# A change to a kernel

A Trainium2 kernel in raw Bass. Each change is traced through the code before it is run; then its result is given, and at the end why.

## The inputs

From the reference program:

~~~python
D_MODEL = 1024
BATCH = 1
SEQ = 1024
DEPTH = 1
N_MIXERS = 3
PLE_DIM = 256
EPS = 1e-6
ATTN_HEADS = 16
ATTN_KV_HEADS = 4
ATTN_HEAD_DIM = 64
WINDOW = 128
ATTN_BLOCK = 128
CONV_WIDTH = 31
SSM_EXPAND = 2
SSM_D_INNER = SSM_EXPAND * D_MODEL
SSM_HEAD_DIM = 64
SSM_HEADS = SSM_D_INNER // SSM_HEAD_DIM
SSM_GROUPS = 8
SSM_STATE = 128
SSM_CONV = 4
SSM_CHUNK = 128
MLP_HIDDEN = 4 * D_MODEL
kernel_name = "hybrid_swa_conformer_ssd_trunk"
~~~

The reference program's inputs, by name, type and shape:

~~~text
x: float32 [1, 1024, 1024]
p: float32 [1, 1, 1024, 256]
mix_norm_g: float32 [1, 1024]
mlp_norm_g: float32 [1, 1024]
ple_norm_g: float32 [1, 1024]
a_wqkv: float32 [1, 1024, 1536]
a_q_norm_g: float32 [1, 64]
a_k_norm_g: float32 [1, 64]
a_sinks: float32 [1, 16]
a_wo: float32 [1, 1024, 1024]
b_w_pw1: float32 [0, 1024, 2048]
b_b_pw1: float32 [0, 2048]
b_w_dw: float32 [0, 31, 1024]
b_b_dw: float32 [0, 1024]
b_ln_g: float32 [0, 1024]
b_ln_b: float32 [0, 1024]
b_w_pw2: float32 [0, 1024, 1024]
b_b_pw2: float32 [0, 1024]
c_w_in: float32 [0, 1024, 6176]
c_w_conv: float32 [0, 4, 4096]
c_b_conv: float32 [0, 4096]
c_dt_bias: float32 [0, 32]
c_A_log: float32 [0, 32]
c_D: float32 [0, 32]
c_norm_g: float32 [0, 2048]
c_w_out: float32 [0, 2048, 1024]
m_w1: float32 [1, 1024, 4096]
m_w2: float32 [1, 4096, 1024]
ple_w_proj: float32 [1, 256, 1024]
ple_w_gate: float32 [1, 1024, 1024]
~~~

## The kernel

This version passes the check below. Parts that the changes do not touch are left out, as marked.

~~~python
from contextlib import ExitStack
import concourse.bass as bass
from concourse import mybir
F32 = mybir.dt.float32
F32R = mybir.dt.float32r
ALU = mybir.AluOpType
ACT = mybir.ActivationFunctionType
AX = mybir.AxisListType
P = 128
BANK = 512
EPS = 1e-6
WO_DVE, WO_POOL = (0, 1, 4, 5, 6, 7), (2, 3)
# ... lines 13 to 30 left out
def trunk_layer(nc, x, p, mix_g, mlp_g, ple_g, wqkv, gq, gk, sinks, wo, w1, w2, w_proj, w_gate, out):
    T, D = x.shape
    HD = gq.shape[0]
    H = sinks.shape[0]
    QKV = wqkv.shape[1]
    KV = (QKV // HD - H) // 2
    G = H // KV
    NB = T // P
    KT = D // P
# ... lines 40 to 44 left out
    assert (KT, NB, G, KV, HD, NG, PT, NC) == (8, 8, 4, 4, 64, 8, 2, 2)
# ... lines 46 to 56 left out
    with ExitStack() as ctx:
        def sem(name):
            return ctx.enter_context(nc.semaphore(name))
# ... lines 60 to 69 left out
        wo_raw = sb("wo_raw", [P, KT, D], F32)
# ... lines 71 to 75 left out
        gain = sb("gain", [P, D], F32)
        ident = sb("ident", [P, P], F32)
        gq_s = sb("gq_s", [P, 1], F32)
# ... lines 79 to 93 left out
        columns = sb("columns", [P, KT + 2], F32)
        mix_col, gq_col, gk_col = columns[:, 0:KT], columns[:, KT:KT + 1], columns[:, KT + 1:KT + 2]
# ... lines 96 to 98 left out
        xT = sb("xT", [P, 2, KT, P], F32R, in_a)
        kn = sb("kn", [P, 2 * KV * HD], F32, in_a)
        qn = sb("qn", [P, H * HD], F32, in_a)
        qT = sb("qT", [P, H, P], F32R, in_a)
        kT = sb("kT", [P, 2, KV, 2, P], F32R, in_a)
        vnext = sb("vnext", [P, KV * HD], F32, in_a)
        vz = sb("vz", [P, 2, 2, (2 * KV + 1) * HD], F32R, in_a)
# ... lines 106 to 114 left out
        uT_f = sb("uT_f", [P, 2, KT, T], F32, first_uT)
        first_uT.close()
        uT = sb("uT", [P, 2, KT, T], F32R, in_b)
# ... lines 118 to 127 left out
        heads = {"k": kn[:], "q0": qn[:, 0:H // 2 * HD], "q8": qn[:, H // 2 * HD:H * HD]}
        wq_q = WA[:].rearrange("p (s k n) -> p s k n", s=2, k=KT)
        wq_kv = WB[:].rearrange("p (s k n) -> p s k n", s=2, k=KT)
        wo_s = WA[:].rearrange("p (s k n) -> p s k n", s=2, k=KT)
        w1_s = WB[:].rearrange("p (s k n) -> p s k n", s=2, k=KT)
        w2_s = WA[:, 0:8192].rearrange("p (s k n) -> p s k n", s=2, k=MT)
        hid = WA[:, 8192:16384].rearrange("p (s k n) -> p s k n", s=2, k=MT)
        g1_s = WA[:, 0:8192].rearrange("p (s k n) -> p s k n", s=2, k=KT)
        wp_s = WA[:, 8192:12288].rearrange("p (s k n) -> p s k n", s=2, k=PT)
        eT = WA[:, 12288:16384].rearrange("p (s k n) -> p s k n", s=2, k=PT)
        pair = [ctx.enter_context(nc.psum_tensor(f"pair{i}", [P, 2, BANK], F32)) for i in range(4)]
        ps = [pair[i // 2][:, i % 2, :] for i in range(8)]
# ... lines 140 to 147 left out
        z_buf = {"z11": xr[:], "z21": RES[:, 4, :], "z12": RES[:, 5, :], "z22": RES[:, 6, :],
                 "m1": RES[:, 7, :], "m2": hn[:], "m5": gain[:]}
# ... lines 150 to 198 left out
            return uT[:, s, 4 * k0 + 2 * which:4 * k0 + 2 * which + 2, n0 * BANK:(n0 + 1) * BANK]
        def unit(t, what):
            return raw2[unit_of[t, what] % R2].rearrange("p (k n) -> p k n", k=2)
        posts = [(j, m, i) for j in range(len(PRODUCTS)) for m in range(4) for i in range(len(PRODUCTS[j][4]))]
        def post_tile(n):
            j, m, i = posts[n]
            r, c, op = PRODUCTS[j][4][i]
            return 4 * r + m, c, op
        def posts_until(j):
            return sum(1 for x in posts if x[0] <= j)
        pv_bank = ps[7]
        proj_bank = {"k": ps[0], "q0": ps[1], "q8": ps[0]}
        score_bank = (ps[2], ps[3])
        pT_bank = (ps[4], ps[5])
        tr_bank = (ps[6], ps[1])
        consts_in = sem("consts_in")
        gain_in = sem("gain_in")
        x_in = sem("x_in")
        row_moved = [sem(f"row_moved{i}") for i in range(8)]
        ring_in = [sem(f"ring_in{i}") for i in range(2)]
        emb_in = sem("emb_in")
        out_done = sem("out_done")
        ident_ready = sem("ident_ready")
        ident_zero = sem("ident_zero")
        half_ready = sem("half_ready")
        zeros_ready = sem("zeros_ready")
        dist_step = sem("dist_step")
        bias_first = sem("bias_first")
        bias_full = sem("bias_full")
        scales_ready = sem("scales_ready")
        w_hi = sem("w_hi")
        w_split = sem("w_split")
        wb_in = [sem(f"wb_in{k}") for k in range(KT)]
        wo_hi = sem("wo_hi")
        wo_lo = sem("wo_lo")
        wo_lo_pool = sem("wo_lo_pool")
        x_squared = sem("x_squared")
        x_var = sem("x_var")
        x_rstd = sem("x_rstd")
        x_eps = sem("x_eps")
        gain_zero = sem("gain_zero")
        mix_turned = sem("mix_turned")
        mix_ready = sem("mix_ready")
        xT_done = sem("xT_done")
        xT_hi = sem("xT_hi")
        xT_ready = sem("xT_ready")
        projected = {X: sem(f"{X}_projected") for X in PARTS}
        squared = {X: sem(f"{X}_squared") for X in PARTS}
        summed = {X: sem(f"{X}_summed") for X in PARTS}
        var_ready = {X: sem(f"{X}_var_ready") for X in PARTS}
        rstd_ready = {X: sem(f"{X}_rstd_ready") for X in PARTS}
        normed = {X: sem(f"{X}_normed") for X in PARTS}
        turned = {X: sem(f"{X}_turned") for X in PARTS}
        T_hi = {X: sem(f"{X}_T_hi") for X in PARTS}
        T_ready = {X: sem(f"{X}_T_ready") for X in PARTS}
        k_shifted = sem("k_shifted")
        v_staged = sem("v_staged")
        v_shifted = sem("v_shifted")
        v_hi = sem("v_hi")
        v_ready = sem("v_ready")
        scores_ready = sem("scores_ready")
        biased = sem("biased")
        nmax_ready = sem("nmax_ready")
        sink_placed = sem("sink_placed")
        exps_done = sem("exps_done")
        rden_ready = sem("rden_ready")
        probs_ready = sem("probs_ready")
        probs_turned = sem("probs_turned")
        pT_hi = sem("pT_hi")
        pT_ready = sem("pT_ready")
        pv_done = sem("pv_done")
        attended = sem("attended")
        oT_hi = sem("oT_hi")
        oT_ready = sem("oT_ready")
        wo_half = sem("wo_half")
        xr_in = sem("xr_in")
        h_added = sem("h_added")
        h_squared = sem("h_squared")
        h_var = sem("h_var")
        h_rstd = sem("h_rstd")
        hn_ready = sem("hn_ready")
        uT_done = sem("uT_done")
# ... lines 281 to 338 left out
                    "proj": lambda: wp_s[:, s, k, :]}[kind]()
        def wqkv_in(u):
            return (ring_in[u - 8] if u in (8, 9) else row_moved[u % 10], 16)
        def raw_wqkv(u):
            return (ring[:, u - 8, :] if u in (8, 9) else RES[:, u % 10, :]).rearrange("p (k n) -> p k n", k=2)
        def shaped(raw, like):
            return raw if len(like.shape) == 2 else raw.rearrange("p (k n) -> p k n", k=like.shape[1])
        def pos(r):
            return (r % 2) * 2 + r // 2
        turn_bank = {"q0": ps[1], "q8": ps[6]}
        def q_rows(odd, s):
            return slice(HD, P) if odd != (s == LO) else slice(0, HD)
        def q_heads(X, odd):
            at = 0 if X == "q0" else H // 2
            return slice(at + odd, at + H // 2, 2)
        def out_bank(b, odd, c):
            return ps[6] if isinstance(b, int) and (b, c) == (1, 0) else ps[2 * odd + c]
        def half_done(b, hf):
            if isinstance(b, int) and b < 2:
                return {(0, 0): 1, (1, 0): 2, (0, 1): 3, (1, 1): 4}[b, hf]
            return 2 * b + hf + 1
        def b_banks(odd):
            return (ps[6], ps[7]) if odd else (ps[4], ps[5])
        def d_banks(odd):
            return (ps[2], ps[3]) if odd else (ps[0], ps[1])
        @block.sync
        def _(sp):
            def load_x(b):
                sp.wait_ge(xT_done, 2 * b)
                sp.wait_ge(x_squared, b)
                sp.dma_start(xb[:], x[bass.ds(b * P, P), :]).then_inc(x_in, 16)
            sp.dma_start(xb[:], x[0:P, :]).then_inc(x_in, 16)
            for u in range(U_W1):
                if u >= 10:
                    sp.wait_ge(w_split, u - 10 + 1)
                col = (2 * BANK, 0, BANK)[u // 4]
                sp.dma_start(raw_wqkv(u),
                             rows_of(wqkv, u % 4, col, BANK)).then_inc(*wqkv_in(u))
# ... lines 377 to 383 stand in the diff
                sp.dma_start(wo_raw[:, k, :], wo[k * P:(k + 1) * P, :]).then_inc(wb_in[k], 16)
            def load_residual(b):
                sp.wait_ge(h_added, 2 * b)
                sp.dma_start(xr[:], x[bass.ds(b * P, P), :]).then_inc(xr_in, 16)
            for k in range(4):
                if k >= 2:
                    sp.wait_ge(w_split, U_W1 + k - 1)
                else:
                    sp.wait_ge(w_split, U_W1)
                sp.dma_start(ring[:, k % 2, :].rearrange("p (k n) -> p k n", k=2),
                             rows_of(w1, k, 0, BANK)).then_inc(ring_in[k % 2], 16)
                if k == 1:
                    sp.wait_ge(biased, H * NB)
                    sp.dma_start(xr[:], x[0:P, :]).then_inc(xr_in, 16)
                    load_residual(1)
            def spill_h(b):
                sp.wait_ge(h_added, 2 * b + 2)
                sp.dma_start(h_kept[b], RES[:, b, :]).then_inc(row_moved[b], 16)
            spill_h(0)
            for b in range(2, NB):
                load_residual(b)
                spill_h(b - 1)
            spill_h(NB - 1)
            def load_w1(g):
                for h in range(2):
                    sp.dma_start(raw_w1(g, h), w1[4 * h * P:4 * (h + 1) * P, g * BANK:(g + 1) * BANK]
                                 .rearrange("(k p) n -> p k n", p=P)).then_inc(w1_in[g % 2], 16)
            def spill(z, g):
                sp.dma_start(hid_kept[SPILLED.index(z), g], z_buf[z]).then_inc(spilled[z], 16)
            sp.wait_ge(hn_ready, 4)
            for b in range(4):
                sp.wait_ge(row_moved[b], row_kept(b))
            load_w1(1)
            sp.wait_ge(z_squared, 2)
            spill("z11", 0)
            sp.wait_ge(z_squared, 8)
            spill("z22", 0)
            sp.wait_ge(z_ready, 8)
# ... lines 422 to 465 left out
                    at = g * BANK + r * 2 * P
                    src = w2[at:at + 2 * P, c * BANK:(c + 1) * BANK].rearrange("(k p) n -> p k n", p=P)
                sp.dma_start(unit(t, what), src).then_inc(raw2_in[n % R2], 16)
            for n in range(len(units)):
                load_unit(n)
                if units[n] == (4, 1):
                    load_w2(0)
                    load_w2(1)
                if units[n] == (7, 1):
                    sp.wait_ge(hid_ready, 4)
                    sp.wait_ge(spilled["m1"], 16 * LAST)
                    sp.wait_ge(spilled["m6"], 16 * LAST)
                    sp.wait_ge(spilled["m7"], 16 * LAST)
                    for b in (4, 5, 6, 7, 0, 1, 2, 3):
                        sp.dma_start(RES[:, b, :], h_kept[b]).then_inc(h_back, 16)
                    sp.wait_ge(spilled["m5"], 16 * LAST)
                    sp.dma_start(gain[:], ple_g.partition_broadcast(P)).then_inc(gain_in, 16)
                if units[n] == (9, 1):
                    load_w2(2)
                    load_w2(3)
            sp.wait_ge(op_ready, 2 * STEPS)
            sp.dma_start(emb[:], p.rearrange("(b p) n -> p b n", p=P)).then_inc(emb_in, 16)
            for k in range(4):
                sp.wait_ge(w_split, U_GATE0 + k - 1)
                sp.dma_start(ring[:, k % 2, :].rearrange("p (k n) -> p k n", k=2),
                             rows_of(w_gate, k, 0, BANK)).then_inc(ring_in[k % 2], 16)
            for k in range(PT):
                sp.wait_ge(w_split, U_PROJ + k - 1)
                sp.dma_start(ring[:, k % 2, :], w_proj[k * P:(k + 1) * P, :]).then_inc(ring_in[k % 2], 16)
            for k in range(4):
                sp.wait_ge(w_split, U_GATE1 + k - 1)
                sp.dma_start(ring[:, k % 2, :].rearrange("p (k n) -> p k n", k=2),
                             rows_of(w_gate, k, BANK, BANK)).then_inc(ring_in[k % 2], 16)
            for s in range(NB * NC):
                c, b = s // NB, s % NB
                sp.wait_ge(out_ready, s + 1)
                sp.dma_start(out[b * P:(b + 1) * P, c * BANK:(c + 1) * BANK],
                             RES[:, b, c * BANK:(c + 1) * BANK]).then_inc(out_done, 16)
# ... lines 504 to 510 stand in the diff
            pool.affine_select(out=ident[:], in_=ident[:], compare_op=ALU.not_equal, fill=1.0,
                               base=0, pattern=[[-1, P]], channel_multiplier=1).then_inc(ident_ready, 1)
            pool.wait_ge(half_ready, 1)
            def row_norm(squares, var_sem, rstd_sem, b):
                stand(pool, squares, b + 1)
                pool.tensor_scalar(row_var[:], row_ssq[:], 1.0 / D, EPS, ALU.mult, ALU.add).then_inc(var_sem, 1)
                pool.wait_ge(var_sem, b + 1)
                pool.tensor_tensor(row_rstd[:], row_var[:], half[:, 0:1], ALU.pow).then_inc(rstd_sem, 1)
            def x_norm(b):
                stand(pool, x_squared, b + 1)
                pool.tensor_scalar(row_var[:], row_ssq[:], 1.0 / D, EPS, ALU.mult, ALU.add).then_inc(x_var, 1)
                pool.wait_ge(x_var, b + 1)
                pool.tensor_tensor(row_rstd[:], row_var[:], half[:, 0:1], ALU.pow).then_inc(x_rstd, 1)
                pool.tensor_scalar(row_eps[:], row_var[:], EPS, 1.0, ALU.mult, ALU.mult).then_inc(x_eps, 1)
                stand(pool, x_eps, b + 1)
            def head_norm(X, b):
                stand(pool, summed[X], b + 1)
                pool.tensor_scalar(var[X][:], ssq[X][:], 1.0 / HD, row_eps[:], ALU.mult, ALU.add).then_inc(var_ready[X], 1)
                pool.wait_ge(var_ready[X], b + 1)
                pool.tensor_tensor(rstd[X][:], var[X][:], half[:, 0:NH[X]], ALU.pow).then_inc(rstd_ready[X], 1)
            pool.memset(vz[:].bitcast(F32), 0.0).then_inc(zeros_ready, 1)
            pool.memset(kT[:].bitcast(F32), 0.0).then_inc(zeros_ready, 1)
            pool.iota(dist[:], pattern=[[-1, 2 * P]], base=P, channel_multiplier=1,
                      allow_small_or_imprecise_dtypes=True).then_inc(dist_step, 1)
            pool.wait_ge(dist_step, 1)
            pool.affine_select(out=dist[:], in_=dist[:], compare_op=ALU.is_ge, fill=-1e3 * MASKED,
                               base=P, pattern=[[-1, 2 * P]], channel_multiplier=1).then_inc(dist_step, 1)
            pool.wait_ge(dist_step, 2)
            pool.affine_select(out=dist[:], in_=dist[:], compare_op=ALU.is_ge, fill=-1e3 * MASKED,
                               base=-1, pattern=[[1, 2 * P]], channel_multiplier=-1).then_inc(dist_step, 1)
            pool.wait_ge(dist_step, 3)
            def bias_of(h, cols, ready):
                slope = 2.0 ** (-8.0 * (h + 1) / H)
                pool.tensor_scalar(bias[:, h, cols], dist[:, cols], -slope, 1.0, ALU.mult, ALU.mult).then_inc(ready, 1)
            pool.memset(bias[:, :, 0:P], MASKED).then_inc(bias_first, 1)
            x_norm(0)
            for h in range(H):
                if h == 4:
                    head_norm("k", 0)
# ... lines 550 to 552 left out
            def copy(to, what):
                return pool.tensor_scalar(to, what.bitcast(F32), 1.0, 1.0, ALU.mult, ALU.mult)
# ... lines 555 to 565 left out
            def place_sinks(n, j):
# ... lines 567 to 569 left out
                pool.tensor_scalar(probs[:, i, :, 2 * P], sink[:, G * j:G * j + G], 1.0, 1.0, ALU.mult,
                                   ALU.mult).then_inc(sink_placed, 1)
# ... lines 572 to 617 left out
        def _(act):
            def hi_unit(u, kind, k, free=()):
                for s, v in free:
                    wait(act, s, v)
                if isinstance(u, int) and u < U_W1:
                    act.wait_ge(mix_ready, 1)
                    act.wait_ge(wqkv_in(u)[0], 16 * (u // 10 + 1))
                    for i in range(2):
                        last_half = nc.scalar.activation(split_to(kind, k, HI)[:, i, :], raw_wqkv(u)[:, i, :], ACT.Copy,
                                                         scale=mix_col[:, 2 * k + i:2 * k + i + 1])
# ... lines 628 to 647 left out
            def part_squares(X, b):
# ... lines 649 to 660 left out
                cols = NH[X] * HD
                nc.scalar.activation(kn[:, 0:cols], proj_bank[X][:, 0:cols], ACT.Square).then_inc(squared[X], 1)
            def stage_v(b):
# ... lines 664 to 666 left out
                nc.scalar.activation(vnext[:], ps[0][:, KV * HD:2 * KV * HD], ACT.Copy,
                                     scale=row_rstd[:]).then_inc(v_staged, 1)
            def values(slot, s):
                return vz[:, slot, s, HD:(2 * KV + 1) * HD].rearrange("p (v a d) -> p v a d", v=KV, a=2)[:, :, 0, :]
# ... lines 671 to 677 left out
            def k_hi_part(b):
# ... lines 679 to 682 left out
                nc.scalar.activation(kT[:, HI, :, 1, :], ps[6][:].rearrange("p (a n) -> p a n", a=KV),
                                     ACT.Copy, scale=gk_col).then_inc(T_hi["k"], 1)
            def q_hi_part(X, b, odd):
# ... lines 686 to 688 left out
                nc.scalar.activation(qT[rows, q_heads(X, odd), :], turn_bank[X][rows, :].rearrange("p (a n) -> p a n", a=G),
                                     ACT.Copy, scale=gq_s[rows, :]).then_inc(T_hi[X], 1)
            def exps(n, j):
# ... lines 692 to 694 left out
                for r in range(G):
                    row = probs[:, i, r, 0:2 * P + 1]
                    ex = nc.scalar.activation(row, row, ACT.Exp, bias=nmax[:, i, r:r + 1],
# ... lines 698 to 745 left out
                        q_hi_part("q0", n + 1, 1)
                    if last:
                        last_part(n, j)
                        continue
                    if j == 1:
                        q_hi_part("q8", n, 0)
                        q_hi_part("q8", n, 1)
                    exps(n, j)
                    if j == 1 and not last:
                        part_squares("q0", n + 1)
                    if j == 2 and not last:
                        part_squares("k", n + 1)
                        stage_v(n + 1)
                    if j == 3 and not last:
                        k_hi_part(n + 1)
                    if not (first and j < 2):
                        attention_out(*before(n, j, 2))
                    if not (first and j < 1):
                        pT_hi_part(t - 1)
                    if j == 1:
                        v_hi_part(n)
                    if j == 0 and not last:
                        x_squares(n + 1)
                    if isinstance(n, int) and n == NB - 2 and j == 1:
                        oT_hi_half(0, 0)
                        oT_hi_half(0, 1)
            def oT_hi_half(b, hf):
                if isinstance(b, int) and b < 3:
                    act.wait_ge(xT_done, 2 * NB)
                    act.wait_ge(x_squared, NB)
                    act.wait_ge(attended, GROUPS * (b + 1))
                else:
                    act.wait_ge(attended, NB * GROUPS)
                if isinstance(b, int):
                    if b > 0:
                        act.wait_ge(wo_half, half_done(b - 1, hf))
                else:
                    act.wait_ge(wo_half, 2 * b + (hf - 1))
                src = RES[:].rearrange("p b n -> p (b n)")[:, bass.ds(b * D + hf * BANK, BANK)]
# ... lines 785 to 792 stand in the diff
            xT_hi_half(0, 0)
            xT_hi_half(0, 1)
            hi_unit(0, "kv", 0)
            hi_unit(1, "kv", 1)
            hi_unit(2, "kv", 2)
            hi_unit(3, "kv", 3)
            x_squares(0)
            hi_unit(4, "q0", 0)
            hi_unit(5, "q0", 1)
            part_squares("k", 0)
            stage_v(0)
            hi_unit(6, "q0", 2)
            hi_unit(7, "q0", 3)
            act.wait_ge(scales_ready, 1)
            k_hi_part(0)
            hi_unit(8, "q8", 0)
            hi_unit(9, "q8", 1)
            part_squares("q0", 0)
            hi_unit(10, "q8", 2)
            hi_unit(11, "q8", 3)
            q_hi_part("q0", 0, 0)
            q_hi_part("q0", 0, 1)
            body(0, first=True)
            with act.Fori(1, NB - 2) as n:
                body(n)
            body(NB - 2)
            body(NB - 1, last=True)
            attention_out(NB - 1, GROUPS - 2)
            pT_hi_part(NB * GROUPS - 1)
            oT_hi_half(1, 1)
            oT_hi_half(2, 0)
            attention_out(NB - 1, GROUPS - 1)
            oT_hi_half(2, 1)
            def h_squares(b, summed_sem, base, bb):
                act.wait_ge(attended, NB * GROUPS)
                wait(act, uT_done, 2 * bb)
                stand(act, summed_sem, base + 2 * b + 2)
                src = RES[:].rearrange("p b n -> p (b n)")[:, bass.ds(b * D, D)]
                nc.scalar.activation(hn[:], src, ACT.Square, accum_out=row_ssq[:]).then_inc(h_squared, 1)
# ... lines 832 to 854 left out
            def relu(i):
# ... lines 856 to 861 left out
                nc.scalar.activation(z_of(i), ps[i % 4][:], ACT.Relu).then_inc(z_relu, 1)
# ... lines 863 to 968 left out
            def gate(s):
# ... lines 970 to 973 left out
                nc.scalar.activation(sig[:, s % 2, :], ps[4 + s % 2][:], ACT.Sigmoid).then_inc(sig_ready, 1)
# ... lines 975 to 977 left out
            for q in range(4):
                act.wait_ge(emb_turned, q + 1)
                act.wait_ge(w2_done, 2 * NB)
                nc.scalar.activation(eT[:, HI, q // 2, (q % 2) * BANK:(q % 2 + 1) * BANK], ps[q][:],
# ... lines 982 to 989 left out
        def _(dve):
            def lo_unit(u, kind, k):
# ... lines 992 to 994 left out
                if isinstance(u, int) and u < U_W1:
                    for i in range(2):
                        last_half = nc.vector.scalar_tensor_tensor(
                            out=dst[:, i, :], in0=raw_wqkv(u)[:, i, :], scalar=mix_col[:, 2 * k + i:2 * k + i + 1],
                            in1=top[:, i, :].bitcast(F32), op0=ALU.mult, op1=ALU.subtract)
# ... lines 1000 to 1007 left out
            def head_sums(X, b):
                dve.wait_ge(squared[X], b + 1)
                cols = NH[X] * HD
                nc.vector.tensor_reduce(ssq[X][:], kn[:, 0:cols].rearrange("p (h d) -> p h d", d=HD), AX.X,
                                        ALU.add).then_inc(summed[X], 1)
            def head_scale(X, b):
# ... lines 1014 to 1016 left out
                cols = NH[X] * HD
                if X != "k":
                    wait(dve, turned[X], b)
                    nc.vector.tensor_tensor(
                        heads[X].rearrange("p (h d) -> p h d", d=HD),
                        proj_bank[X][:, 0:cols].rearrange("p (h d) -> p h d", d=HD),
                        rstd[X][:].unsqueeze(2).to_broadcast([P, NH[X], HD]), ALU.mult).then_inc(normed[X], 1)
                    return
                nc.vector.tensor_tensor(
                    heads[X].rearrange("p (h a d) -> p h a d", a=2, d=HD),
                    proj_bank[X][:, 0:cols].rearrange("p (h d) -> p h d", d=HD).unsqueeze(2)
                    .to_broadcast([P, NH[X], 2, HD]),
                    rstd[X][:].unsqueeze(2).unsqueeze(3).to_broadcast([P, NH[X], 2, HD]), ALU.mult
                ).then_inc(normed[X], 1)
            def k_lo_part(b):
                dve.wait_ge(T_hi["k"], b + 1)
                nc.vector.scalar_tensor_tensor(
                    out=kT[:, LO, :, 1, :], in0=ps[6][:].rearrange("p (a n) -> p a n", a=KV),
                    scalar=gk_col, in1=kT[:, HI, :, 1, :].bitcast(F32), op0=ALU.mult,
                    op1=ALU.subtract).then_inc(T_ready["k"], 1)
            def q_lo_part(X, b, odd):
                high, low = q_rows(odd, HI), q_rows(odd, LO)
                dve.wait_ge(T_hi[X], 2 * b + (1 + odd))
                nc.vector.scalar_tensor_tensor(
                    out=qT[low, q_heads(X, odd), :], in0=turn_bank[X][high, :].rearrange("p (a n) -> p a n", a=G),
                    scalar=gq_s[high, :], in1=qT[high, q_heads(X, odd), :].bitcast(F32), op0=ALU.mult,
                    op1=ALU.subtract).then_inc(T_ready[X], 1)
            def v_lo_part(b):
                def values(s):
                    return vz[:, 1, s, HD:(2 * KV + 1) * HD].rearrange("p (v a d) -> p v a d", v=KV, a=2)[:, :, 0, :]
# ... lines 1047 to 1049 left out
            def add_bias(n, j, first):
# ... lines 1051 to 1064 left out
                nc.vector.scalar_tensor_tensor(out=nmax[:, i, :], in0=rmax[:, i, :], scalar=-1.0,
                                               in1=nsink[:, G * j:G * j + G], op0=ALU.mult,
# ... lines 1067 to 1071 left out
            def scale_probs(n, j):
                t, i = 4 * n + j, j % 2
                dve.wait_ge(rden_ready, t + 1)
                for r in range(G):
                    ts = nc.vector.tensor_scalar(probs[:, i, r, 0:2 * P], probs[:, i, r, 0:2 * P], rden[:, i, r:r + 1],
                                                 None, ALU.mult)
# ... lines 1078 to 1118 left out
                    if j == 0:
                        head_sums("q8", n)
                    add_bias(n, j, first)
                    if j == 0:
                        if not last:
                            xT_lo_half(n + 1, 0)
                            xT_lo_half(n + 1, 1)
                        head_scale("q8", n)
                    if j == 1:
                        q_lo_part("q8", n, 0)
                        q_lo_part("q8", n, 1)
                    if j == 2:
                        if isinstance(n, int) and n == NB - 2:
                            oT_lo_half(0, 0)
                            oT_lo_half(0, 1)
                        if not last:
                            head_sums("k", n + 1)
                            head_scale("q0", n + 1)
                            head_scale("k", n + 1)
                    if j == 3 and not last:
                        q_lo_part("q0", n + 1, 0)
                        q_lo_part("q0", n + 1, 1)
                    invert(n, j)
                    if j == 1 and not last:
                        head_sums("q0", n + 1)
                    scale_probs(n, j)
                    if j == 3 and not last:
                        k_lo_part(n + 1)
                    if not (first and j < 1):
                        pT_lo_part(t - 1)
                    if j == 1:
                        v_lo_part(n)
            flat = RES[:].rearrange("p b n -> p (b n)")
            def wo_lo_unit(k):
                dve.wait_ge(wo_hi, k + 1)
                nc.vector.tensor_tensor(wo_s[:, LO, k, :], wo_raw[:, k, :], wo_s[:, HI, k, :].bitcast(F32),
                                        ALU.subtract).then_inc(wo_lo, 1)
            def oT_lo_half(b, hf):
                dve.wait_ge(oT_hi, 2 * b + (hf + 1))
# ... lines 1158 to 1169 stand in the diff
            lo_unit(4, "q0", 0)
            lo_unit(5, "q0", 1)
            head_sums("k", 0)
            lo_unit(6, "q0", 2)
            head_scale("k", 0)
            lo_unit(7, "q0", 3)
            k_lo_part(0)
            lo_unit(8, "q8", 0)
            head_sums("q0", 0)
            lo_unit(9, "q8", 1)
            lo_unit(10, "q8", 2)
            head_scale("q0", 0)
            lo_unit(11, "q8", 3)
            dve.wait_ge(consts_in, 16)
            nc.vector.tensor_scalar(nsink[:], sink[:], -1.0, None, ALU.mult)
            q_lo_part("q0", 0, 0)
            q_lo_part("q0", 0, 1)
            body(0, first=True)
            with dve.Fori(1, NB - 2) as n:
                body(n)
            body(NB - 2)
            body(NB - 1, last=True)
            pT_lo_part(NB * GROUPS - 1)
            oT_lo_half(1, 1)
            def add_attention(b, odd):
                dve.wait_ge(wo_half, half_done(b, 1))
                dve.wait_ge(xr_in, 16 * b + 16)
                dve.wait_ge(oT_ready, 2 * b + 2)
                for c in range(NC):
                    nc.vector.tensor_tensor(flat[:, bass.ds(b * D + c * BANK, BANK)], out_bank(b, odd, c)[:],
                                            xr[:, c * BANK:(c + 1) * BANK], ALU.add).then_inc(h_added, 1)
            def h_norm(b, bb, gains):
                dve.wait_ge(gain_in, 16 * (gains + 2))
                dve.wait_ge(h_rstd, bb + 1)
                nc.vector.scalar_tensor_tensor(out=hn[:], in0=flat[:, bass.ds(b * D, D)], scalar=row_rstd[:],
                                               in1=gain[:], op0=ALU.mult, op1=ALU.mult).then_inc(hn_ready, 1)
            def uT_lo_part(b, bb, banks):
                for hf in range(2):
                    dve.wait_ge(uT_hi, 2 * bb + (hf + 1))
                    nc.vector.tensor_tensor(uT[:, LO, 4 * hf:4 * hf + 4, bass.ds(b * P, P)],
                                            banks[hf][:].rearrange("p (k n) -> p k n", k=4),
                                            uT[:, HI, 4 * hf:4 * hf + 4, bass.ds(b * P, P)].bitcast(F32),
                                            ALU.subtract).then_inc(uT_ready, 1)
            def step(b, odd, last=False):
                if not last:
                    oT_lo_half(b + 1, 0)
                    oT_lo_half(b + 1, 1)
                add_attention(b, odd)
                uT_lo_part(b - 2, b - 2, b_banks(odd))
                h_norm(b - 1, b - 1, 2)
            add_attention(0, False)
            oT_lo_half(2, 0)
            oT_lo_half(2, 1)
            h_norm(0, 0, 2)
            add_attention(1, True)
            for k in range(2):
                lo_unit(U_W1 + k, "w1", k)
            step(2, False)
            with dve.Fori(0, (NB - 4) // 2) as i:
                step(2 * i + 3, True)
                step(2 * i + 4, False)
            for k in range(2, 4):
                lo_unit(U_W1 + k, "w1", k)
            step(NB - 1, True, last=True)
            def square(i):
                dve.wait_ge(z_relu, i + 1)
                nc.vector.tensor_tensor(z_of(i), ps[i % 4][:], z_of(i), ALU.mult).then_inc(z_squared, 1)
            def u(s, khalf, thalf):
                return u_quadrant(s, khalf, thalf).bitcast(F32)
            def t1_first():
                dve.wait_ge(wo_half, 2 * NB)
                dve.wait_ge(uT_ready, 2 * NB)
                nc.vector.tensor_tensor(tsum[T1], u(HI, 0, 1), u(HI, 0, 0), ALU.subtract).then_inc(t_step, 1)
            def t1_second():
# ... lines 1244 to 1301 left out
            def join_chains(q):
# ... lines 1303 to 1309 left out
                if name == "z21":
                    dve.wait_ge(z_clipped, g)
                    nc.vector.tensor_tensor(buf, y[:], buf, ALU.mult).then_inc(zq_ready, 1)
# ... lines 1313 to 1320 left out
            def square_joined(q):
# ... lines 1322 to 1327 left out
                nc.vector.scalar_tensor_tensor(out=buf, in0=buf, scalar=0.0, in1=buf, op0=ALU.max,
                                               op1=ALU.mult).then_inc(zq_ready, 1)
# ... lines 1330 to 1432 left out
            def post(n):
# ... lines 1434 to 1441 left out
                bank = ps[4 * (posts[n][0] % 2) + posts[n][1]]
# ... lines 1443 to 1457 left out
            def add_group(b, c):
# ... lines 1459 to 1462 left out
                nc.vector.tensor_tensor(RES[:, b, cols], ps[4 + a % 4][:], RES[:, b, cols],
# ... lines 1464 to 1472 left out
            def add_gated(s):
# ... lines 1474 to 1477 left out
                nc.vector.tensor_tensor(sig[:, s % 2, :], ps[6 + s % 2][:], sig[:, s % 2, :],
                                        ALU.mult).then_inc(gated, 1)
# ... lines 1480 to 1483 left out
            for q in range(4):
                cols = slice((q % 2) * BANK, (q % 2 + 1) * BANK)
                dve.wait_ge(eT_hi, q + 1)
                nc.vector.tensor_tensor(eT[:, LO, q // 2, cols], ps[q][:], eT[:, HI, q // 2, cols].bitcast(F32),
# ... lines 1488 to 1497 left out
        def _(pe):
            def turn_x(b):
# ... lines 1500 to 1503 left out
                for hf in range(2):
                    for k in range(4):
                        kt = 4 * hf + k
                        mm = nc.tensor.transpose(tr_bank[hf][:, k * P:(k + 1) * P], xb[:, kt * P:(kt + 1) * P], ident[:])
                    mm.then_inc(xT_done, 1)
            def project(X, b, first_block=False, kts=range(KT)):
# ... lines 1510 to 1515 left out
                for kt in kts:
                    if first_block and kt % 2 == 0:
                        pe.wait_ge(w_split, 4 * PARTS.index(X) + kt // 2 + 1)
                    for i, (s, m) in enumerate(PASSES):
                        mm = nc.tensor.matmul(proj_bank[X][:], xT[:, s, kt, :], w[:, m, kt, at:at + BANK],
                                              start=(kt == 0 and i == 0), stop=(kt == KT - 1 and i == 2))
                if kts[-1] == KT - 1:
                    mm.then_inc(projected[X], 1)
            def turn_k(b):
# ... lines 1525 to 1529 left out
                for v in range(KV):
                    mm = nc.tensor.transpose(ps[6][:, v * P:(v + 1) * P], kn[:, v * P:(v + 1) * P], ident[:])
                mm.then_inc(turned["k"], 1)
            def turn_q(X, b, after_x=True):
# ... lines 1534 to 1538 left out
                for a in range(4):
                    mm = nc.tensor.transpose(turn_bank[X][:, a * P:(a + 1) * P],
                                             heads[X][:, a * P:(a + 1) * P], ident[:])
# ... lines 1542 to 1554 left out
            def turn_probs(n, j):
# ... lines 1556 to 1558 left out
                for kt in range(2):
                    for r in range(G):
                        mm = nc.tensor.transpose(pT_bank[kt][:, pos(r) * P:(pos(r) + 1) * P],
                                                 probs[:, j % 2, r, kt * P:(kt + 1) * P], ident[:])
                    mm.then_inc(probs_turned, 1)
            def weigh_values(n, j):
# ... lines 1565 to 1569 left out
                for kt in range(2):
                    for s, m in PASSES:
                        for odd in range(2):
                            at = 2 * HD * j + (0 if odd else HD)
                            mm = nc.tensor.matmul(pv_bank[:, 0:2 * P], vz[:, kt, s, at:at + 2 * HD],
# ... lines 1575 to 1580 left out
            def body(n, first=False, last=False):
                for j in range(GROUPS):
# ... lines 1583 to 1587 left out
                    if j == 1:
# ... lines 1589 to 1591 left out
                        if not last:
                            project("q0", n + 1, kts=range(5, KT))
# ... lines 1594 to 1596 left out
                    if j == 3 and not last:
                        turn_q("q0", n + 1)
                        project("q8", n + 1, kts=range(KT) if isinstance(n, int) and n == NB - 2 else Q8_HEAD)
                        turn_k(n + 1)
                    if last and j == 1:
                        project_out(0, False, ks=range(0, 2))
                    if last and j == 2:
                        project_out(0, False, ks=range(2, 3))
                    if last and j == 3:
                        project_out(1, True, ks=range(0, 4), cs=range(0, 1))
                    if not (first and j < 2):
                        weigh_values(*before(n, j, 2))
                    if last and j == 2:
                        project_out(0, False, ks=range(3, 4))
                    if not (first and j < 1):
                        turn_probs(*before(n, j, 1))
            def project_out(b, odd, ks=range(KT), cs=range(NC)):
                if isinstance(b, int) and b == 0:
                    pe.wait_ge(normed["q8"], NB)
                    pe.wait_ge(T_ready["q0"], 2 * NB)
                if isinstance(b, int) and b == 1 and 0 in cs:
                    pe.wait_ge(T_ready["q8"], 2 * NB)
                if isinstance(b, int) and b == 1 and 1 in cs:
                    pe.wait_ge(biased, H * NB)
                wait(pe, h_added, 2 * b - 2)
                for k in ks:
                    hf = k // 4
                    if k == ks[0] or k == 4:
                        pe.wait_ge(oT_ready, 2 * b + (hf + 1))
                    if isinstance(b, int) and b < 2:
                        if k in WO_DVE:
                            pe.wait_ge(wo_lo, WO_DVE.index(k) + 1)
                        else:
                            pe.wait_ge(wo_lo_pool, WO_POOL.index(k) + 1)
                    for c in cs:
                        for i, (s, m) in enumerate(PASSES):
                            mm = nc.tensor.matmul(out_bank(b, odd, c)[:], oT[:, hf, s, k % 4 * P:(k % 4 + 1) * P],
                                                  wo_s[:, m, k, c * BANK:(c + 1) * BANK],
                                                  start=(k == 0 and i == 0), stop=(k == KT - 1 and i == 2))
                    if k % 4 == 3 and NC - 1 in cs:
                        mm.then_inc(wo_half, 1)
            def warm_up(count):
# ... lines 1639 to 1651 stand in the diff
            project("q0", 0, first_block=True, kts=range(6, KT))
            project("q8", 0, first_block=True, kts=Q8_HEAD)
            turn_q("q0", 0)
            body(0, first=True)
            with pe.Fori(1, NB - 2) as n:
                body(n)
            body(NB - 2)
            body(NB - 1, last=True)
            project_out(1, True, ks=range(0, 4), cs=range(1, NC))
            weigh_values(NB - 1, GROUPS - 2)
            turn_probs(NB - 1, GROUPS - 1)
            project_out(0, False, ks=range(4, KT))
            weigh_values(NB - 1, GROUPS - 1)
            project_out(1, True, ks=range(4, KT))
            def turn_h(b, bb, banks):
                pe.wait_ge(hn_ready, bb + 1)
                if isinstance(bb, int) and bb < 2:
                    pe.wait_ge(pT_ready, 2 * NB * GROUPS)
                    pe.wait_ge(attended, NB * GROUPS)
                wait(pe, uT_ready, 2 * bb - 2)
                for hf in range(2):
                    for k in range(4):
                        kt = 4 * hf + k
                        mm = nc.tensor.transpose(banks[hf][:, k * P:(k + 1) * P], hn[:, kt * P:(kt + 1) * P], ident[:])
                    mm.then_inc(uT_done, 1)
            def step(b, odd):
                project_out(b, odd)
                turn_h(b - 2, b - 2, b_banks(odd))
            step(2, False)
            step(3, True)
            with pe.Fori(0, (NB - 4) // 2) as i:
                step(2 * i + 4, False)
                step(2 * i + 5, True)
            for i in range(2 * MT):
                th, m = i // MT, i % MT
                if i == 0:
                    pe.wait_ge(w_split, U_W2)
                    pe.wait_ge(h_added, 2 * NB - 2)
# ... lines 1690 to 1695 left out
                for kt in range(KT):
                    for q, (s, r) in enumerate(PASSES):
                        mm = nc.tensor.matmul(ps[i % 4][:], w1_s[:, s, kt, m * P:(m + 1) * P],
                                              uT[:, r, kt, th * BANK:(th + 1) * BANK],
                                              start=(kt == 0 and q == 0), stop=(kt == KT - 1 and q == 2))
# ... lines 1701 to 1741 left out
            def contract(t):
# ... lines 1743 to 1749 left out
                for m in range(4):
                    for k in range(2):
                        for n, (s, r) in enumerate(PASSES):
                            mm = nc.tensor.matmul(ps[4 * (j % 2) + m][:], operand(t, 0, s)[:, k, m * P:(m + 1) * P],
# ... lines 1754 to 1758 left out
            for b in range(NB):
# ... lines 1760 to 1763 left out
                for c in range(NC):
                    a = 2 * b + c
                    wait(pe, h_summed, a - 3)
                    for k in range(MT):
                        for q, (s, r) in enumerate(PASSES):
                            mm = nc.tensor.matmul(ps[4 + a % 4][:], hid[:, s, k, b * P:(b + 1) * P],
# ... lines 1770 to 1775 left out
            def gate(s):
# ... lines 1777 to 1786 left out
                for kt in range(KT):
                    for q, (u, m) in enumerate(PASSES):
                        mm = nc.tensor.matmul(ps[4 + s % 2][:], uT[:, u, kt, b * P:(b + 1) * P], w[:, m, kt, :],
                                              start=(kt == 0 and q == 0), stop=(kt == KT - 1 and q == 2))
                mm.then_inc(gate_done, 1)
            def embed(s):
# ... lines 1793 to 1797 left out
                for k in range(PT):
                    for q, (u, m) in enumerate(PASSES):
                        mm = nc.tensor.matmul(ps[6 + s % 2][:], eT[:, u, k, b * P:(b + 1) * P],
# ... lines 1801 to 1808 left out
            for q in range(4):
                for i in range(4):
                    b = (q % 2) * 4 + i
                    mm = nc.tensor.transpose(ps[q][:, i * P:(i + 1) * P], emb[:, b, (q // 2) * P:(q // 2 + 1) * P],
                                             ident[:])
# ... lines 1814 to 1839 left out
~~~

## The check

Each version is built for the chip and then run in the instruction-level simulator with its race detector on. The run must end, and the outputs must be finite and agree with the reference within bounds. A version can fail by a data race, a semaphore race, a deadlock, NaN or inf, wrong values, a read of memory that it has not written, or a refusal by the build. The simulator fills memory that was never written with NaN and refuses most reads of bytes that still belong to an earlier tile. The race detector takes semaphore waits and drains, with what follows from them, as order. Queue order serves between TensorE's matmuls and transposes, except in the row-tile case below; on another engine it does not order a compute instruction's write after an earlier compute instruction's read, whatever the distance. It also counts as data races, when nothing orders them, two engines on one PSUM bank and 32-partition quadrant, reads included; two matmuls from different row tiles of one tiling mode into one bank and quadrant; and two Pool instructions in which different Q7 cores both read or both write the same 16 partitions, the cores being counted from each operand's start partition. A wait on an engine's compute instruction covers its earlier compute instructions. Most reads of SBUF or PSUM bytes last written under another tensor's name are refused, padding included.

## Change 1, to the kernel above

~~~diff
--- before.py
+++ after.py
@@ -377,7 +377,7 @@
             sp.dma_start(sink[:], sinks.partition_broadcast(P)).then_inc(consts_in, 16)
             with sp.Fori(1, NB) as b:
                 load_x(b)
-            sp.wait_ge(mix_ready, 1)
+            sp.wait_ge(mix_ready, 2)
             sp.dma_start(gain[:], mlp_g.partition_broadcast(P)).then_inc(gain_in, 16)
             sp.wait_ge(projected["k"], NB)
             for k in range(KT):
@@ -504,7 +504,7 @@
             sp.wait_ge(out_done, 16 * NB * NC)
         @block.gpsimd
         def _(pool):
-            pool.memset(gain[:, 0:P], 0.0).then_inc(gain_zero, 1)
+            pool.memset(gain[:, 0:2 * P], 0.0).then_inc(gain_zero, 1)
             pool.memset(half[:], -0.5).then_inc(half_ready, 1)
             pool.memset(ident[:], 0.0).then_inc(ident_zero, 1)
             pool.wait_ge(ident_zero, 1)
@@ -785,8 +785,8 @@
                 nc.scalar.activation(oT[:, hf, HI, :], src, ACT.Copy).then_inc(oT_hi, 1)
             act.wait_ge(gain_zero, 1)
             act.dma_start(gain[0:KT, 0:P], mix_g.rearrange("(k p) -> k p", p=P)).then_inc(gain_in, 16)
-            for row, g in ((KT, gq), (KT + 1, gk)):
-                act.dma_start(gain[row:row + 1, 0:P].rearrange("a (r d) -> a r d", r=2),
+            for row, g in ((0, gq), (1, gk)):
+                act.dma_start(gain[row:row + 1, P:2 * P].rearrange("a (r d) -> a r d", r=2),
                               g.partition_broadcast(2).unsqueeze(0)).then_inc(gain_in, 16)
             act.wait_ge(half_ready, 1)
             nc.scalar.activation(warm[:], half[:, 0:1], ACT.Exp)
@@ -1158,12 +1158,14 @@
                 nc.vector.tensor_tensor(oT[:, hf, LO, :], flat[:, bass.ds(b * D + hf * BANK, BANK)],
                                         oT[:, hf, HI, :].bitcast(F32), ALU.subtract).then_inc(oT_ready, 1)
             dve.wait_ge(mix_turned, 1)
-            nc.vector.tensor_scalar(columns[:], ps[3][:, 0:KT + 2], 1.0, None, ALU.mult).then_inc(mix_ready, 1)
-            dve.wait_ge(mix_ready, 1)
-            nc.vector.tensor_scalar(gq_s[:], gq_col, HD ** -0.5, None, ALU.mult).then_inc(scales_ready, 1)
+            nc.vector.tensor_scalar(mix_col, ps[3][:, 0:KT], 1.0, None, ALU.mult).then_inc(mix_ready, 1)
             xT_lo_half(0, 0)
             xT_lo_half(0, 1)
             lo_unit(0, "kv", 0)
+            dve.wait_ge(mix_turned, 2)
+            nc.vector.tensor_scalar(columns[:, KT:KT + 2], ps[3][:, P:P + 2], 1.0, None, ALU.mult).then_inc(mix_ready, 1)
+            dve.wait_ge(mix_ready, 2)
+            nc.vector.tensor_scalar(gq_s[:], gq_col, HD ** -0.5, None, ALU.mult).then_inc(scales_ready, 1)
             lo_unit(1, "kv", 1)
             lo_unit(2, "kv", 2)
             lo_unit(3, "kv", 3)
@@ -1639,13 +1641,14 @@
                 pe.wait_ge(ident_ready, 1)
                 for _ in range(count):
                     nc.tensor.transpose(ps[2][:, 0:P], ident[:], ident[:])
-            def turn_mix():
-                pe.wait_ge(gain_in, 16 * 3)
-                nc.tensor.transpose(ps[3][:, 0:P], gain[:, 0:P], ident[:]).then_inc(mix_turned, 1)
+            def turn_small(i):
+                pe.wait_ge(gain_in, 16 * (1 + 2 * i))
+                nc.tensor.transpose(ps[3][:, i * P:(i + 1) * P], gain[:, i * P:(i + 1) * P], ident[:]).then_inc(mix_turned, 1)
             warm_up(WARM_UP // 3)
-            turn_mix()
             turn_x(0)
+            turn_small(0)
             warm_up(WARM_UP // 3)
+            turn_small(1)
             project("k", 0, first_block=True)
             project("q0", 0, first_block=True, kts=range(0, 6))
             turn_k(0)
~~~

### Trace

1. The diff, hunk by hunk.
 - SP: the `mlp_g` load into `gain` waits `mix_ready` 2 instead of 1.
 - Pool: the zero memset widens from `gain[:, 0:P]` to `gain[:, 0:2 * P]`.
 - ACT: the `gq` and `gk` rows move from rows 8, 9 of columns 0:128 to rows 0, 1 of columns 128:256. All three small DMAs still increment `gain_in`.
 - DVE: the single copy of `columns` becomes two, `ps[3][:, 0:KT]` after `mix_turned` 1 and `ps[3][:, P:P + 2]` after `mix_turned` 2. `gq_s` moves behind `lo_unit(0, "kv", 0)`.
 - PE: `turn_mix` becomes `turn_small(i)`, waiting `gain_in` 16 * (1 + 2 * i), that is 16 and 48, and writing columns 0:128 and 128:256 of `ps[3]`. `turn_x(0)` now goes ahead of `turn_small(0)`.

2. Values and layout. `mix_g` lands in rows 0..7 of columns 0:128, so its transpose puts row k in column k, and `ps[3][:, 0:8]` gives `mix_col`. `gq`, repeated twice over 2 x 64 = 128 elements, is row 0 of the second block, so its transpose is PSUM column 128. `gk` becomes column 129. `columns[:, KT:KT + 2]` takes 128:130, so `gq_col` and `gk_col` receive the right vectors. The other rows of both blocks are zeros from the widened memset, so no NaN enters the transposes. Two 128-column fp32 blocks fill 1024 bytes of the 2 KiB bank, which fits.

3. Ordering of the memset against the DMAs. `act.wait_ge(gain_zero, 1)` stands ahead of all three, and the memset carries that increment over both blocks. Nothing is open there.

4. Could the later load of `mlp_g` overwrite `gain` while PE reads it? SP now waits `mix_ready` 2. The second increment is on a DVE copy that follows `dve.wait_ge(mix_turned, 2)`, and that follows both PE reads. The full-width write is therefore ordered, and it adds the fourth 16, for a total of 64. `h_norm` waits 16 * (2 + 2) = 64, which agrees.

5. Readers of the columns. `hi_unit` for the wqkv units waits `mix_ready` 1 and reads only `mix_col`. The later DVE write covers columns 8 and 9, disjoint bytes. `k_hi_part(0)` is behind `act.wait_ge(scales_ready, 1)`, and `gq_s` is computed after `mix_ready` 2. `k_lo_part(0)` waits `T_hi["k"]`, which comes after that on ACT. The `gq_s` instruction reads `gq_col` behind `dve.wait_ge(mix_ready, 2)`, so its same-engine read is covered.

6. Is there a cycle? PE needs `x_in` for `turn_x(0)`, then `gain_in` for the small transposes. ACT issues the three DMAs before `xT_hi_half(0, 0)`. DVE takes `mix_turned` 1, then the two halves of xT, then unit 0, whose ACT half needs `mix_ready` 1, already given. `mix_turned` 2 needs only `gain_in` 48 and warm-up transposes. Nothing in this chain waits on a later item, so the printed lines show no deadlock.

7. The wait for 16. `turn_small(0)` executes `pe.wait_ge(gain_in, 16)`. ACT issues, with no wait between them, the `mix_g` DMA (+16), the `gq` DMA (+16) and the `gk` DMA (+16), all on the same semaphore. Is the first 16 necessarily the `mix_g` completion? The Trainium skill's page on DMA bandwidth and descriptors says that completion is not FIFO per issuing engine, and that two DMAs in flight sharing one semaphore can fill each other's counts. For HWDGE it adds that the sequencer posts 16 - k at once for a DMA on k engines. The `mix_g` destination has 8 rows, so at most 8 engines are used and at least 8 counts are posted at once. The `gq` DMA's source and destination lead with size-2 dims once size 1 is skipped, so it uses at most 2 engines and posts at least 14 at once. Already 8 + 14 = 22 exceeds 16 with no data landed.

8. So the wait can be met by increments of `mix_g`, `gq` or `gk`. Before the change, one wait for 48 required all three in full. Now 16 is an intermediate count on a semaphore with 48 in flight. This is a wait that different increments can meet. It also leaves the PE read of `gain[:, 0:P]` unordered with the `mix_g` write, as a consequence of the same wait. The wait for 48 in `turn_small(1)` is sound, because the fourth increment is held until `mix_ready` 2.

9. Bank 3 between PE and DVE. After `turn_small(0)` PE runs warm-up transposes into `ps[2]` and then `turn_small(1)` writes `ps[3][:, 128:256]`. That write waits only `gain_in` 48. DVE, after `mix_turned` 1, reads `ps[3][:, 0:8]`. Does any PE wait cover the DVE read? `warm_up` waits `ident_ready`, and `turn_small` waits nothing from DVE. The columns are disjoint, but all four quadrants of one bank are shared. The Trainium skill's PSUM page says that TensorE writing and VectorE reading one bank and quadrant collide whatever the address. This is a second fault, a PSUM bank conflict, whose accesses nothing orders.

10. Other moved work. `turn_x(0)` writes `ps[6]` and `ps[1]`, while the small transposes use `ps[3]` and the warm-ups `ps[2]`, so the move makes no new bank pair. The first `project("k", 0)` writes `ps[0]`. Later use of `ps[3]` is as a score bank in `body(0)`, well after the second copy by way of `scales_ready` and `k_hi_part`.

11. Weighing. Two faults stand. The PE wait on `gain_in` 16 is met first in program order, before the first write to `ps[3]`, and its ambiguity exists on every schedule because three DMAs are issued back to back on one semaphore. The bank 3 conflict between `turn_small(1)` and the DVE copy comes later and would be reported as a data race if the semaphore report did not stop the run. The forecast is a semaphore race, with a data race as the nearest alternative.

Verdict before the run: it fails with a semaphore race (chance of passing: 3 in 100).

### Result

The version failed with a semaphore race.

~~~text
SemaphoreRace: PE (I-4441) waits for semaphore $101 gain_in >= 16, which can be met by Activation (I-897) (incremented it to 16) and also by Activation (I-899) (incremented it to 48): on hardware the wait may pass after either.
~~~

## Trying a fix

Steps 7 and 8 found it: I-897 and I-899 are Activation DMAs sharing $101 `gain_in`, and PE I-4441 waits for 16. The `gq` and `gk` loads must follow the first completion, without another semaphore. Step 9's bank 3 conflict is mended too, by a PE wait.

~~~diff
--- before.py
+++ after.py
@@ -786,4 +786,5 @@
             act.wait_ge(gain_zero, 1)
             act.dma_start(gain[0:KT, 0:P], mix_g.rearrange("(k p) -> k p", p=P)).then_inc(gain_in, 16)
+            act.wait_ge(gain_in, 16)
             for row, g in ((0, gq), (1, gk)):
                 act.dma_start(gain[row:row + 1, P:2 * P].rearrange("a (r d) -> a r d", r=2),
@@ -1649,4 +1650,5 @@
             turn_small(0)
             warm_up(WARM_UP // 3)
+            pe.wait_ge(mix_ready, 1)
             turn_small(1)
             project("k", 0, first_block=True)
~~~

Only `mix_g` can now supply the first 16; the two later loads are ordered after its completion, and 48 still needs both. `mix_ready` 1 comes after the DVE read of bank 3, so the second transpose follows it. Neither wait closes a cycle: the first DVE copy needs only `mix_turned` 1. The remaining risk is a hidden conflict involving a left-out line, such as the first score write to `ps[3]`; that seems small. Chance of passing: 90 in 100.

The patched version passed the check.

The run confirms that the two waits together pass; neither hunk was run alone, and nothing was run on a chip. The patch cures the fault: it orders the loads, and the split remains. A separate semaphore for `gq` and `gk`, which the try set aside, would also have mended the semaphore race. Given up are these loads' overlap with `mix_g` and ACT's freedom to run on meanwhile.

## Why change 1 failed

The deciding rule is on the Trainium skill's DMA page: completion is not FIFO per issuing engine, so with several DMAs in flight on one semaphore only the full sum shows that the data has landed. Before the change, `pe.wait_ge(gain_in, 16 * 3)` was such a full sum.

A chip could be harmed too. By the page's account, PE could transpose `gain[:, 0:P]` before `mix_g` lands and give wrong `mix_col` scales (not run).

The trace in hindsight. The forecast was right. Steps 7 and 8 decided it, and their recount holds: at least 8 + 14 = 22 early counts. Step 6 rests on left-out lines for the `x_in` wait and the unit waits.

Step 9's second fault, the unordered `turn_small(1)` write against the DVE read of `ps[3][:, 0:KT]`, was not reported. By the PSUM page it was real in the failing version. The patched version does not have it, since `pe.wait_ge(mix_ready, 1)` puts the second transpose after that read. The results do not settle whether the checker would also have reported it.

To carry over. When one wait for the full sum of several DMAs is split into earlier partial waits, check that each partial count can be met only by the DMAs that it counts: every other increment must be ordered after the wait or after those DMAs' completion. Check also that a split PE write does not land in a PSUM bank and quadrant that another engine may still be using, with no wait between the two.
